# A change to a kernel

A Trainium2 kernel in Tile. Each change is traced through the code before it is run; then its result is given, and at the end why.

## The inputs

From the reference program:

~~~python
D_MODEL = 2048
BATCH = 1
SEQ = 256
DEPTH = 1
N_META = 16
HEAD_DIM = 64
RWKV_HEADS = 16
RWKV_WIDTH = RWKV_HEADS * HEAD_DIM
FOX_HEADS = 16
FOX_WIDTH = FOX_HEADS * HEAD_DIM
DECAY_LORA = 96
AAA_LORA = 96
GATE_LORA = 256
D_FF = -(-8 * D_MODEL // (3 * 256)) * 256
Q_BLOCK = 128
RMS_EPS = 1e-6
GN_EPS = 64e-5
ATTN_SCALE = HEAD_DIM ** -0.5
RWKV_SPLITS = (RWKV_WIDTH, 2 * RWKV_WIDTH, 3 * RWKV_WIDTH,
               3 * RWKV_WIDTH + DECAY_LORA, 3 * RWKV_WIDTH + DECAY_LORA + AAA_LORA)
RWKV_COLS = 3 * RWKV_WIDTH + DECAY_LORA + AAA_LORA + GATE_LORA
FOX_SPLITS = (FOX_WIDTH, 2 * FOX_WIDTH, 3 * FOX_WIDTH)
FOX_COLS = 3 * FOX_WIDTH + FOX_HEADS
N_IN = RWKV_COLS + FOX_COLS + 2 * D_MODEL
kernel_name = 'hybrid_rwkv7_fox_meta_gated_block'
F32 = jnp.float32
_drawn_inputs = setup_inputs
def setup_inputs(seed: int = 0) -> dict:
    key = jax.random.key(seed)
    ks = jax.random.split(key, 24)
    nrm = lambda k, shape, scale: jax.random.normal(k, shape, F32) * scale
    Dp = DEPTH
    return {
        'x': nrm(ks[0], (BATCH, SEQ, D_MODEL), 1.0),
        'meta_tokens': nrm(ks[1], (N_META, D_MODEL), 1.0),
        'norm1_g': 1.0 + nrm(ks[2], (Dp, D_MODEL), 0.05),
        'w_in': nrm(ks[3], (Dp, D_MODEL, N_IN), D_MODEL ** -0.5),
        'rwkv_mu': jax.random.uniform(ks[4], (Dp, RWKV_COLS), F32, 0.0, 1.0),
        'rwkv_w0': jax.random.uniform(ks[5], (Dp, RWKV_WIDTH), F32, -5.0, -1.0),
        'rwkv_w2': nrm(ks[6], (Dp, DECAY_LORA, RWKV_WIDTH), 0.5 * DECAY_LORA ** -0.5),
        'rwkv_a0': nrm(ks[7], (Dp, RWKV_WIDTH), 0.1),
        'rwkv_a2': nrm(ks[8], (Dp, AAA_LORA, RWKV_WIDTH), 0.5 * AAA_LORA ** -0.5),
        'rwkv_g2': nrm(ks[9], (Dp, GATE_LORA, RWKV_WIDTH), GATE_LORA ** -0.5),
        'rwkv_k_k': 0.85 + nrm(ks[10], (Dp, RWKV_WIDTH), 0.05),
        'rwkv_k_a': 1.0 + nrm(ks[11], (Dp, RWKV_WIDTH), 0.05),
        'rwkv_r_k': nrm(ks[12], (Dp, RWKV_HEADS, HEAD_DIM), 0.1),
        'rwkv_gn_w': 1.0 + nrm(ks[13], (Dp, RWKV_WIDTH), 0.05),
        'rwkv_gn_b': nrm(ks[14], (Dp, RWKV_WIDTH), 0.01),
        'fox_q_norm_g': 1.0 + nrm(ks[15], (Dp, HEAD_DIM), 0.05),
        'fox_k_norm_g': 1.0 + nrm(ks[16], (Dp, HEAD_DIM), 0.05),
        'fox_f_bias': jax.random.uniform(ks[17], (Dp, FOX_HEADS), F32, 1.0, 4.0),
        'w_branch_a': nrm(ks[18], (Dp, RWKV_WIDTH, D_MODEL), RWKV_WIDTH ** -0.5),
        'w_branch_b': nrm(ks[19], (Dp, FOX_WIDTH, D_MODEL), FOX_WIDTH ** -0.5),
        'w_o': nrm(ks[20], (Dp, D_MODEL, D_MODEL), D_MODEL ** -0.5),
        'norm2_g': 1.0 + nrm(ks[21], (Dp, D_MODEL), 0.05),
        'w_gate_up': nrm(ks[22], (Dp, D_MODEL, 2 * D_FF), D_MODEL ** -0.5),
        'w_down': nrm(ks[23], (Dp, D_FF, D_MODEL), D_FF ** -0.5),
    }
def setup_inputs(seed=0):
    import zlib
    import numpy as np
    out = dict(_drawn_inputs(seed))
    spreads = {}
    factors = {'rwkv_w2': 6.449,
     'rwkv_a0': 4.238,
     'rwkv_k_k': 21.54,
     'rwkv_k_a': 3.464,
     'rwkv_gn_w': 3.502,
     'rwkv_gn_b': 28.693,
     'fox_q_norm_g': 7.979,
     'fox_k_norm_g': 5.95}
    for name, (base, spread) in spreads.items():
        noise = np.random.default_rng([zlib.crc32(name.encode()), seed]).standard_normal(out[name].shape)
        drawn = base * np.exp(spread * noise) if base else spread * noise
        out[name] = __import__('jax').numpy.asarray(drawn.astype(out[name].dtype))
    for name, factor in factors.items():
        out[name] = (out[name] * factor).astype(out[name].dtype)
    return out
~~~

## The kernel

This version passes the check below. Parts that the changes do not touch are left out, as marked.

~~~python
import math
from contextlib import ExitStack
import concourse.bass as bass
import concourse.tile as tile
from concourse import mybir
from concourse._compat import with_exitstack
from concourse.masks import make_identity
F32 = mybir.dt.float32
F32R = mybir.dt.float32r
I32 = mybir.dt.int32
AF = mybir.ActivationFunctionType
ALU = mybir.AluOpType
AX = mybir.AxisListType
PSUM = bass.MemoryType.PSUM
DRAM = bass.MemoryType.DRAM
P = 128
D = 2048
NMETA = 16
T = 256
L = NMETA + T
HD = 64
MR = HD + NMETA
W = 1024
DFF = 5632
RMS_EPS = 1e-6
GN_EPS = 64e-5
KAPPA = math.exp(-0.5)
NEG = -1.0e30
R1, R2 = 0.703952253, 2.38924456
ROOT = 0.375 * R1
KT = D // P
C_FOX = 3520
C_FL = 6592
C_GATE = 6608
COLS = {}
NCOL = 0
for _n, _k in (("n1", 16), ("mu", 24), ("mu_w", 1), ("mu_a", 1), ("mu_g", 2), ("w0", 8), ("a0", 8), ("k_k", 8),
               ("k_a", 8), ("r_k", 8), ("gn_w", 8), ("gn_b", 8), ("q_g", 1), ("k_g", 1), ("n2", 16)):
    COLS[_n] = NCOL
    NCOL += _k
NLO = 464
RAWB = 4
WB = 4
ZB = 6
MB = 4
EB = 8
GATEB = 3
PSM = 4
WCOLS = 4 * L
PLACE = (0, 16, 24)
APART = (1, 32, 32)
PLACE_T = (8, 16)
SHIFT = 96
LANES = 108
BETWEEN = 2
MIX = 0.47
FAST = list(range(4, 14))
SLOW = [i for i in range(22) if i not in FAST]
ORDER = [SLOW[:4] + [i for pair in zip(FAST, SLOW[4:] + FAST[-1:]) for i in pair],
         SLOW[:1] + [i for pair in zip(FAST, SLOW[1:]) for i in pair] + SLOW[11:]]
# ... lines 61 to 67 stand in the diff
HOP = 3050
SPREAD = 12000
PREP = 5200
LANE = 24000
GAP = 250
HOLD = 3500
LERP = 2800
BIAS = 30000
STEP = 1000
NORM = 6500
SUMS = 3500
X_V = 1900
X_SC = 1600
X_EXP = 1100
X_DIV = 2600
X_PT = 2000
X_PT0 = 4400
Y_SQ = 1400
N_SUM = 2000
N_FIRST = 1800
N_ROOT = 3600
Y_KK = 2900
Y_DECAY = 1400
Y_AB = 6000
Y_MAT = 2900
Y_NEXT = 5200
Y_BONUS = 1200
Y_TRBK = 1400
Y_TRV = 1100
Y_TR0 = 1600
Y_RHS = 1400
Y_U = 1400
Y_XT = 1400
Y_QT = 1200
Y_GN = 1400
FORGET = 14000
SCALES = 2500
@with_exitstack
def hybrid_block(ctx, tc, A, out, dbg=None):
    nc = tc.nc
    dbg = dbg or {}
    x = A["x"][0]
    w_in = A["w_in"][0]
    def dump(name, ap):
        if name in dbg:
            nc.sync.dma_start(dbg[name], ap)
    cp = ctx.enter_context(tc.tile_pool(name="cp", bufs=1))
    wp = ctx.enter_context(tc.tile_pool(name="wp", bufs=1))
    psm = ctx.enter_context(tc.tile_pool(name="psm", bufs=PSM, space=PSUM))
    psa = ctx.enter_context(tc.tile_pool(name="psa", bufs=8 - PSM, space=PSUM))
    dp = ctx.enter_context(tc.tile_pool(name="dp", bufs=1, space=DRAM))
    def main_ps(name):
        return psm.tile([P, 512], F32, tag="main", name=name)
    def aux_ps(name):
        return psa.tile([P, 512], F32, tag="aux", name=name)
    ident = cp.tile([P, P], F32, tag="ident", name="ident")
    make_identity(nc, ident)
    bones = cp.tile([P, P], F32R, tag="bones", name="bones")
    bsum = cp.tile([P, 2], F32, tag="bsum", name="bsum")
    nc.gpsimd.memset(bsum, 0.0)
    mup = cp.tile([P, P], F32, tag="mup", name="mup")
    cmask = cp.tile([P, P], F32, tag="cmask", name="cmask")
    nc.gpsimd.memset(cmask, 0.0)
    nc.gpsimd.affine_select(out=cmask, in_=cmask, compare_op=ALU.is_ge, fill=NEG, base=0,
                            pattern=[[-1, P]], channel_multiplier=1)
    for h in range(2):
# ... lines 134 to 136 left out
        for i, op in enumerate((ALU.is_gt, ALU.is_ge)):
# ... lines 138 to 197 left out
    raw0 = wp.tile([P, 1024], F32, tag="raw", name="raw", bufs=RAWB)
# ... lines 199 to 209 left out
    def xsplit(i, m):
        k = 2 * i + m
        src, sc = (xs[i][:, m, :], vc("n1", k)) if k > 0 else (x0[:, :L], x0[:, L:])
        nc.scalar.activation(xh[:, k, :], src, AF.Copy, scale=sc)
        nc.vector.scalar_tensor_tensor(xl[:, k, :], src, sc, xh[:, k, :].bitcast(F32),
                                       op0=ALU.mult, op1=ALU.subtract)
    def squares(i):
        if i == 0:
            for m, src in enumerate((x0[:, :L], xs[0][:, 1, :])):
                nc.scalar.activation(xsum[:, m, :], src, AF.Square)
            return
        nc.scalar.activation(xs[i], xs[i], AF.Square)
        nc.vector.tensor_tensor(xsum, xsum, xs[i], op=ALU.add)
    def rsqrt_steps(pool, y, x, shape, tag):
        t = shape if pool is None else pool.tile(shape, F32, tag=tag, name=tag)
        nc.vector.tensor_scalar(y.bitcast(I32), x.bitcast(I32), -0.5, 1595932665.0, op0=ALU.mult, op1=ALU.add)
        nc.vector.tensor_tensor(t, y, y, op=ALU.mult)
        nc.vector.scalar_tensor_tensor(t, x, -1.0, t, op0=ALU.mult, op1=ALU.mult)
        nc.vector.scalar_tensor_tensor(y, t, R2, y, op0=ALU.add, op1=ALU.mult)
# ... lines 229 to 231 left out
        nc.vector.scalar_tensor_tensor(t, t, 10.0 / 3.0, t, op0=ALU.add, op1=ALU.mult)
        nc.vector.tensor_scalar(t, t, ROOT, 5.0 * ROOT, op0=ALU.mult, op1=ALU.add)
# ... lines 234 to 238 left out
    def rstd1():
        parts = [et(f"{n}1").bitcast(F32R) for n in ("xqh", "xql")]
        split(*parts, xsum)
        def back():
# ... lines 243 to 246 left out
            nc.vector.tensor_scalar(ms, ps, 1.0 / D, RMS_EPS, op0=ALU.mult, op1=ALU.add)
# ... lines 248 to 258 left out
    def wload(parts, n, between=None, lay=None):
        raw = wp.tile([P, 1024], F32, tag="raw", name="raw", bufs=RAWB)
        wh = wp.tile([P, WCOLS], F32R, tag="wh", name="wh", bufs=WB)
        wl = wp.tile([P, WCOLS], F32R, tag="wl", name="wl", bufs=WB)
        if lay is not None:
            (_, _, shape, ((_, src),)), = parts
            odd, *first = lay
            nc.sync.dma_start(raw.rearrange("p (k c) -> p k c", c=shape[1]), src)
            if odd is None:
                rr = raw.rearrange("p (r c) -> p r c", c=T)
                th, tl = (t.rearrange("p (r c) -> p r c", c=L)[:, :, s:s + T] for t, s in zip((wh, wl), first))
            else:
                rr = raw.rearrange("p (j q c) -> p q j c", q=2, c=shape[1])
                th, tl = ((t if odd else t[:, s:s + 1024]).rearrange("p (q e) -> p q e", q=2)
                          [:, :, odd and s:(odd and s) + 512].rearrange("p q (j c) -> p q j c", c=shape[1])
                          for t, s in zip((wh, wl), first))
            nc.scalar.activation(th, rr, AF.Copy)
            nc.vector.tensor_tensor(tl, rr, th.bitcast(F32), op=ALU.subtract)
            return [(th, tl)]
        res = []
        for prow, c0, shape, srcs in parts:
# ... lines 280 to 283 left out
            kw = {f"d{i}": d for i, d in enumerate(shape)}
            def v(t):
                return t[:prow, c0:c0 + size].rearrange(f"p ({names}) -> p {names}", **kw)
            for sel, src in srcs:
                nc.sync.dma_start(v(raw)[sel], src)
# ... lines 289 to 291 left out
            nc.scalar.activation(wh[:prow, cs_], raw[:prow, cs_], AF.Copy)
            nc.vector.tensor_tensor(wl[:prow, cs_], raw[:prow, cs_], wh[:prow, cs_].bitcast(F32), op=ALU.subtract)
# ... lines 294 to 296 left out
    def kblock(ap):
        return ap.rearrange("(k p) c -> p k c", p=P)
# ... lines 299 to 346 left out
    def run(jobs):
        for load, mul in jobs:
# ... lines 349 to 361 left out
    def halves(dst, ps):
        nc.scalar.activation(dst, ps[:, :T], AF.Copy)
        nc.vector.tensor_tensor(dst, dst, ps[:, T:], op=ALU.add)
    def cm_jobs(wap, nk, act, n0, n, post, alloc=main_ps, name="cm", two=True, lay=PLACE):
# ... lines 366 to 368 left out
        def mk(q):
            def load():
                return wload([(P, 0, [kb, cols], [((ALL,), kblock(wap[q * kb * P:(q + 1) * kb * P, :]))])], 1024,
# ... lines 372 to 391 left out
    def lerp(ps, rows, mucol, dst, full, later=None):
# ... lines 393 to 401 left out
        if later is None:
            nc.vector.tensor_tensor(d[:rows, :n], pr, cu, op=ALU.subtract)
        else:
            nc.gpsimd.tensor_tensor(d[:rows, :n], pr, cu, op=ALU.subtract)
        def finish():
            nc.vector.scalar_tensor_tensor(dst, d[:rows, :n], mucol, cu, op0=ALU.mult, op1=ALU.add)
# ... lines 408 to 415 left out
    def split(hi, lo_, src):
        nc.scalar.activation(hi, src, AF.Copy)
        nc.vector.tensor_tensor(lo_, src, hi.bitcast(F32), op=ALU.subtract)
# ... lines 419 to 430 left out
    def lora_jobs():
        box = []
        def mk(q):
            def load():
                raw = raw0 if q == 0 else wp.tile([P, 1024], F32, tag="raw", name="raw", bufs=RAWB)
                wh = wp.tile([P, WCOLS], F32R, tag="wh", name="wh", bufs=WB)
                wl = wp.tile([P, WCOLS], F32R, tag="wl", name="wl", bufs=WB)
                if q > 0:
                    nc.sync.dma_start(raw[:, :2 * NLO], A["lora"][q])
                if 0 < q < 7:
                    xload(q + 1)
                for k in range(2):
                    cs = slice(k * NLO, (k + 1) * NLO)
                    if q == 0 and k == 0:
                        nc.vector.tensor_copy(wh[:, cs], raw[:, cs])
                    xsplit(q, k)
                    if q > 0 or k > 0:
                        nc.scalar.activation(wh[:, cs], raw[:, cs], AF.Copy)
                    nc.vector.tensor_tensor(wl[:, cs], raw[:, cs], wh[:, cs].bitcast(F32), op=ALU.subtract)
# ... lines 450 to 453 left out
            def mul(w):
# ... lines 455 to 459 left out
                for k in range(2):
                    kt = q * 2 + k
                    if q == 0:
                        for i, (w_, x_) in enumerate(((wh, xh), (wh, xl), (wl, xh))):
                            for ps, c0, m, n0, n in outs:
                                nc.tensor.matmul(ps[:m, :n], w_[:, k, c0:c0 + m], x_[:, kt, n0:n0 + n],
# ... lines 466 to 472 left out
                if q == 7:
                    for i, rows in enumerate((96, 112)):
# ... lines 475 to 486 left out
    def lora_post(pw, pa, pg0, pg1):
# ... lines 488 to 490 left out
        split(twh, twl, tw[:96, :L])
        ad = zt_("ad")
        lerp(pa, 96, vc("mu_a")[:96], ad[:96, :L], True)
        split(adh, adl, ad[:96, :L])
        nc.vector.tensor_tensor(fl[flr, :], pa[flr, :L], rsb[flr], op=ALU.mult)
        nc.vector.tensor_scalar(fl[flr, :], fl[flr, :], vc("mu_a")[flr], None, op0=ALU.add)
        for i, pg in enumerate((pg0, pg1)):
# ... lines 498 to 500 left out
            split(sgh[:, i, :], sgl[:, i, :], sg[:, :T])
    def forget_gate():
# ... lines 503 to 507 left out
        nc.vector.scalar_tensor_tensor(fa[flr, :L], fl[flr, :], 0.0, fa[flr, :L], op0=ALU.min, op1=ALU.subtract)
        nc.vector.tensor_tensor_scan(fc[flr, :], ones[flr, 0:1].to_broadcast([16, L]),
                                     fa[flr, :L], 0.0, op0=ALU.mult, op1=ALU.add)
# ... lines 511 to 531 left out
    def head_sums(dst, sqs, name):
# ... lines 533 to 537 left out
        return [(dst[:, 4 * i:4 * i + 4], ps[:, 4 * i:4 * i + 4]) for i in range(2)]
    def head_norms(xs, root, dst, floor, name):
        parts = []
        for m in range(2):
            hi, lo_ = (zt_(f"{n}{name}{m}")[:, :L].bitcast(F32R) for n in ("nh", "nl"))
            split(hi, lo_, xs[m])
# ... lines 544 to 546 left out
        for m in range(2):
            ps = aux_ps(f"{name}{m}")[:, :L]
            for i, part in enumerate(parts[m]):
# ... lines 550 to 563 left out
        for m in range(2):
            nc.vector.tensor_tensor(xs[m], xs[m], zs[m], op=ALU.mult)
            nc.vector.scalar_tensor_tensor(ys[m], xs[m], -3.0, ys[m], op0=ALU.add, op1=ALU.mult)
            nc.vector.scalar_tensor_tensor(dst[:, m, :], ys[m], -0.5, dst[:, m, :], op0=ALU.mult, op1=ALU.mult)
    def rwkv_jobs(g):
# ... lines 569 to 572 left out
        jobs = []
        def post(nm, off, full):
            def f(pss):
                for m in range(2):
                    mc = vc("mu", off // P + g * 2 + m)
                    dst = box[nm]
                    lerp(pss[m], P, mc, dst[:, m, :] if full else dst[:, m, :T], full, box["done"])
            return f
        for nm, off, full in (("k", 1024, True), ("v", 2048, True), ("r", 0, False)):
            n0, n = (0, L) if full else (14, T + 2)
            jobs += cm_jobs(w_in[:, off + c0:off + c0 + 256], KT, xhl, n0, n, post(nm, off, full), name=f"{nm}{g}", lay=APART)
        def load():
            cs_ = slice(c0, c0 + 256)
            return wload([(96, 0, [2, 256], [((ALL, 0), A["rwkv_w2"][0][:, cs_]), ((ALL, 1), A["rwkv_a2"][0][:, cs_])]),
                          (P, 512, [2, 256], [((ALL,), kblock(A["rwkv_g2"][0][:, cs_]))])], 1024)
        def mul(w):
# ... lines 589 to 597 left out
            with tc.manual_schedule(engines={nc.scalar.engine}):
                for m in range(2):
                    nc.scalar.activation(gg[:, m, :], pgs[m], AF.Copy)
                for nm, i, dh, dl, bname in (("sig", 0, twh, twl, "w0"), ("aa", 1, adh, adl, "a0")):
                    dst = box[nm] = et(f"{nm}{g}")
                    for m in range(2):
# ... lines 604 to 606 left out
                        nc.scalar.activation(dst[:, m, :], ps, AF.Sigmoid, bias=vc(bname, 2 * g + m))
                nc.scalar.preload_act_table_set("natural_log_exp_and_others")
            spawn(rwkv_bg(g, box), HOP)
        jobs.append((load, mul))
        return jobs
    def hb(h):
# ... lines 613 to 615 left out
    def bcast(ap, n):
        return ap.unsqueeze(1).to_broadcast([P, n, ap.shape[1]])
    def rwkv_bg(g, box):
# ... lines 619 to 625 left out
        for m in range(2):
            nc.vector.tensor_scalar(kf[:, m, :], ag[:, m, :], 1.0, vi("k_a", m), op0=ALU.subtract, op1=ALU.mult)
        nc.vector.scalar_tensor_tensor(kf, kf, 1.0, kr, op0=ALU.add, op1=ALU.mult)
# ... lines 629 to 636 left out
        yield from head_norms([sq[:, m, :] for m in range(2)], root, kk,
                              lambda x_, ps: nc.vector.tensor_scalar(x_, ps, 1e-24, None, op0=ALU.max), f"ss{g}")
        yield Y_KK
        cs = et(f"cs{g}")
        for m in range(2):
            nc.vector.tensor_tensor_scan(cs[:, m, :], scanm, sg_[:, m, :], 0.0, op0=ALU.mult, op1=ALU.add)
        dd = et(f"dd{g}")
        ex = sg_
        nc.vector.tensor_tensor(ex, cs, sg_, op=ALU.subtract)
# ... lines 646 to 656 left out
        def scaled(i, src):
            body = lambda t: t[:, :, NMETA:].rearrange("p m (c t) -> p m c t", t=HD)
            nc.vector.tensor_tensor(bk[:, :, :, i, :], body(src), body(di), op=ALU.mult)
            nc.vector.tensor_tensor(bk0[:, :, i, 0:NMETA], src[:, :, 0:NMETA], di[:, :, 0:NMETA], op=ALU.mult)
# ... lines 661 to 670 left out
        split(*parts, sq[:, :, :T])
# ... lines 672 to 675 left out
        for m in range(2):
            pss = [aux_ps(f"mat{g}{m}{h}") for h in range(2)]
            for c in range(4):
                for h in range(2):
                    pe_mm(pss[h][:, c * P:(c + 1) * P], bk[hb(h), m, c].rearrange("p x t -> p (x t)"),
                                     ar[hb(h), :, m, tok(c)], start=True, stop=True)
            for h in range(2):
                nc.vector.tensor_tensor(NK[:, h, 4 * m:4 * m + 4, :], pss[h].rearrange("p (c w) -> p c w", w=P),
                                        bcast(mup, 4), op=ALU.mult)
# ... lines 685 to 687 left out
        for m in range(2):
            for h in range(2):
                pe_mm(pss[h][:MR, m * NMETA:(m + 1) * NMETA], bk0[hb(h), m].rearrange("p x t -> p (x t)")[:, :MR],
                      ar[hb(h), 0, m, 0:NMETA], start=True, stop=True)
# ... lines 692 to 710 left out
        for h in range(2):
            for m in range(2):
                nc.gpsimd.tensor_copy(NK[0:HD, h, 4 * m:4 * m + 4, 0:HD],
                                      ar[hb(h), 0, m, NMETA:].rearrange("p (c t) -> p c t", t=HD))
        yield Y_NEXT
        bo = ot(f"bo{g}")
        for m in range(2):
            ps = aux_ps(f"bs{g}{m}")[:, :T]
            for i, part in enumerate(parts):
# ... lines 720 to 722 left out
            nc.gpsimd.tensor_scalar(bo[:, m, :], bo[:, m, :], vi("gn_b", m), None, op0=ALU.add)
# ... lines 724 to 740 left out
        for cc in range(2):
            nc.scalar.activation(SV[HD:, :, cc::2, :].rearrange("p h i d -> p i h d"),
                                 ps[hb(cc), :].rearrange("p (i h d) -> p i h d", h=2, d=HD), AF.Copy)
# ... lines 744 to 759 left out
        for s_ in range(31):
# ... lines 761 to 764 left out
            nc.vector.tensor_tensor(xv, xv, tv, op=ALU.add)
# ... lines 766 to 777 left out
        def step(c, S, BK, SV, NK, X, Y):
# ... lines 779 to 784 left out
            for m, h in mh:
                pe_mm(ps[hb(h), m * HD:(m + 1) * HD], NK[:, h, ii(m), 0:HD], SV[:, h, ii(m), :],
# ... lines 787 to 791 left out
            for m, h in mh:
                pe_mm(ps[hb(h), m * HD:(m + 1) * HD], X[hb(h), ii(m), :], R[hb(h), m, :],
                                 start=True, stop=True)
            if not first:
                psy = aux_ps(f"y{g}{c}")
                for m, h in mh:
                    pe_mm(psy[hb(h), m * HD:(m + 1) * HD], ar[hb(h), 1, m, tok(c)], S0[hb(h), m, :],
# ... lines 799 to 802 left out
            if not last:
                ps = aux_ps(f"s{g}{c}")
                for m, h in mh:
                    pe_mm(ps[hb(h), m * HD:(m + 1) * HD], BK[:, h, ii(m), :], SV[:, h, ii(m), :],
                                     start=True, stop=True)
            if not first:
                for m, h in mh:
                    pe_mm(psy[hb(h), m * HD:(m + 1) * HD], NK[:, h, ii(m), HD:], SV[:, h, ii(m), :],
                          start=False, stop=True, skip=True)
            if not last:
                S2 = st_(f"S{g}{c}")
                dcb = dc[:, :, c + 1:c + 2].to_broadcast([P, 2, HD])
                src = pv2(ps)
                if not first:
                    Sa = st_(f"Sa{g}{c}")
                    nc.vector.tensor_tensor(Sa, src, S0, op=ALU.add)
                    src = Sa
                for h in range(2):
                    nc.vector.tensor_tensor(SVm[0:HD, h, c + 1:c + 6:4, :], src[hb(h)], dcb[hb(h)], op=ALU.mult)
                nc.vector.tensor_tensor(S2, src, dcb, op=ALU.mult)
# ... lines 823 to 855 left out
        nc.vector.tensor_reduce(s1, Y, axis=AX.X, op=ALU.add)
        nc.vector.tensor_scalar(s1, s1, 1.0 / HD, None, op0=ALU.mult)
        nc.vector.tensor_tensor(Y, Y, s1.unsqueeze(2).to_broadcast([P, 8, HD]), op=ALU.subtract)
# ... lines 859 to 861 left out
        nc.vector.tensor_reduce(s2, ysq, axis=AX.X, op=ALU.add)
        nc.vector.tensor_scalar(s1, s2, 1.0 / HD, GN_EPS, op0=ALU.mult, op1=ALU.add)
# ... lines 864 to 870 left out
        for cc in range(2):
            for h in range(2):
                dst = yg[hb(h)].rearrange("p m (e f t) -> p m e f t", f=2, t=HD)[:, :, :, cc, :]
                src = ps[hb(cc), :].rearrange("p (m e h t) -> p m e h t", m=2, e=2, h=2)[:, :, :, h, :]
                if h == cc:
                    nc.scalar.activation(dst, src, AF.Copy)
                else:
                    nc.vector.tensor_copy(dst, src)
        for m in range(2):
            nc.vector.scalar_tensor_tensor(yg[:, m, :], yg[:, m, :], vi("gn_w", m), bo[:, m, :],
                                           op0=ALU.mult, op1=ALU.add)
# ... lines 882 to 890 left out
    def fox_jobs(g):
# ... lines 892 to 895 left out
        jobs = []
# ... lines 897 to 901 left out
        def q_norms(sqs):
            for i, (d, ps) in enumerate(head_sums(hs, sqs, f"fss{g}")):
                nc.vector.tensor_scalar(d, ps, 1.0 / HD, eps1[:, i:i + 1], op0=ALU.mult, op1=ALU.add)
# ... lines 905 to 907 left out
        def k_norms(sqs):
# ... lines 909 to 911 left out
            yield from head_norms(sqs, root, kn,
                                  lambda x_, ps: nc.vector.scalar_tensor_tensor(
                                      x_, ps, 1.0 / HD, epsw, op0=ALU.mult, op1=ALU.add), f"fk{g}")
            ready.append(1)
        def post(dst, n):
            def f(pss):
                sqs = []
                for m in range(2):
                    ps = pss[m]
                    if dst is vv:
                        nc.scalar.activation(dst[:, m, :], ps[:, :n], AF.Copy)
                        continue
                    sq = sqf(m)
                    if dst is qn:
                        halves(dst[:, m, :], ps)
                        nc.scalar.activation(sq[:, :n], dst[:, m, :], AF.Square)
                    else:
                        nc.scalar.activation(sq, ps[:, :n], AF.Square)
                        nc.scalar.activation(dst[:, m, :], ps[:, :n], AF.Copy, scale=qk8)
                    sqs.append(sq)
                if dst is vv:
                    spawn(fox_bg(g, qn, kn, vv, hs, hr, ready), HOP)
                else:
                    spawn((q_norms if dst is qn else k_norms)(sqs), SUMS)
            return f
        for off, dst, n0, n in ((0, qn, NMETA, T), (1024, kn, 0, L), (2048, vv, 0, L)):
            jobs += cm_jobs(w_in[:, off + c0:off + c0 + 256], KT, xhl, n0, n, post(dst, n), name=f"f{off}{g}",
                            lay=PLACE if dst is qn else APART)
        return jobs
    def fox_bg(g, qn, kn, vv, hs, hr, ready):
# ... lines 942 to 959 left out
        def biases(m):
# ... lines 961 to 964 left out
            for h in range(2):
                for t, b_ in enumerate((b1[:, h, :], bias[:, h, :])):
                    nc.gpsimd.tensor_scalar(b_, bias[:, h, :NMETA + (t + 1) * P], cq[:, t, h0 + h:h0 + h + 1],
                                            hs[:, qc(t, m, h)], op0=ALU.add, op1=ALU.mult)
            nc.gpsimd.tensor_tensor(b1[:, :, d0], b1[:, :, d0], cmb, op=ALU.add)
            nc.gpsimd.tensor_tensor(bias[:, :, d1], bias[:, :, d1], cmb, op=ALU.add)
            return b1, bias
        nq = [NMETA + P, L]
        def scores(m, b1, bias):
# ... lines 974 to 976 left out
            for t in range(2):
                for h in range(2):
                    pe_mm(pss[h][:, cq_[t]], qn[hb(h), m, t * P:(t + 1) * P], kn[hb(h), m, :nq[t]],
                          start=True, stop=True)
            for t in range(2):
                n = nq[t]
                for h in range(2):
# ... lines 984 to 986 left out
                    nc.vector.tensor_tensor_reduce(s[:, :n], pss[h][:, cq_[t]], bb, 1.0, -3.0e38, op0=ALU.add,
# ... lines 988 to 996 left out
        for m in range(2):
# ... lines 998 to 1018 left out
            for i in range(3):
                for h in range(2):
                    vs = slice(m * P + h * HD, m * P + (h + 1) * HD)
                    o = po[hb(h), :T]
# ... lines 1023 to 1036 left out
    todo = [(j, b) for j in range(8) for b in range(2)]
# ... lines 1038 to 1044 left out
    def gate_jobs():
        j, b = todo.pop(0)
        def post(pss):
            for m in range(2):
                if gt is None:
# ... lines 1050 to 1052 left out
                    spilled.add((j, b))
# ... lines 1054 to 1062 left out
    while len(todo) > 1:
# ... lines 1064 to 1079 left out
    def split_group(g):
        for dst, src in ((yas, ya), (ybs, yb)):
            gs = slice(2 * g, 2 * g + 2)
            split(dst[:, gs, 0, NMETA:], dst[:, gs, 1, NMETA:], src[:, gs])
    def branch_jobs(j):
# ... lines 1085 to 1088 left out
        jobs = []
        def post(b):
            def f(pss):
                if b == 0:
                    tf = tl.rearrange("p b m t -> p (b m) t")
                    nc.vector.tensor_tensor(tf, tf, bcast(rsb[:, NMETA:], 4), op=ALU.mult)
# ... lines 1095 to 1097 left out
                if b == 1:
                    nc.vector.tensor_tensor(tl[:, 0], tl[:, 0], tl[:, 1], op=ALU.add)
                    split(mgh[:, 2 * j:2 * j + 2, :], mgl[:, 2 * j:2 * j + 2, :], tl[:, 0])
            return f
        for b, (wn, act) in enumerate((("w_branch_a", yas), ("w_branch_b", ybs))):
            jobs += cm_jobs(A[wn][0][:, j * 256:(j + 1) * 256], 8, act, NMETA, T, post(b),
                            alloc=aux_ps, name=f"br{b}{j}", two=False, lay=APART)
        return jobs
    ahead = gate_jobs()
    for g, job in enumerate(ahead):
        run([job])
# ... lines 1109 to 1130 left out
    def sums_of_tokens(sr, name, u0, u1, turned):
        (a11, a21), (a12, a22) = ((u[:, :P], u[:, P:]) for u in (u0, u1))
        sx = sr[:, 1].bitcast(F32)
        if turned:
            for n, x_, y_ in ((0, a21, a22), (1, sx[:, 0], a11)):
                nc.vector.scalar_tensor_tensor(sx[:, n], x_, -1.0, y_, op0=ALU.mult, op1=ALU.subtract)
        else:
            for n, x_, y_, op in ((0, a21, a22, ALU.add), (1, sx[:, 0], a11, ALU.subtract)):
                nc.vector.tensor_tensor(sx[:, n], x_, y_, op=op)
        for n, x_, y_ in ((2, a11, a21), (3, a12, sx[:, 1])):
            nc.vector.tensor_tensor(sx[:, n], x_, y_, op=ALU.subtract)
        yield LATER
        split(sr[:, 0], sr[:, 1], sx)
        d = dp.tile([P, 2, 4, P], F32, tag=name, name=name)
        nc.gpsimd.dma_start(d, sr.bitcast(F32))
        return d
    hsd = []
    def tm_jobs(wap, nk, ah, al, post, name, lay=PLACE_T):
        box = []
        def mk(q):
            def load():
                return wload([(P, 0, [2, 512], [((ALL,), kblock(wap[q * 256:(q + 1) * 256, :]))])], 1024,
                             lay=(None, *lay))
            def mul(w):
# ... lines 1155 to 1157 left out
                end = q == nk // 2 - 1
                for k, t in ((0, 0), (1, 0), (0, 1), (1, 1)):
# ... lines 1160 to 1167 left out
                    if end and k == 1:
# ... lines 1169 to 1171 left out
    for j in range(4):
        js = slice(j * 512, (j + 1) * 512)
        nc.sync.dma_start(hh[:, :, js], x[:, js].rearrange("(t p) c -> p t c", p=P))
        def post(t, ps, j=j, js=js):
            nc.vector.tensor_tensor(hh[:, t, js], ps, hh[:, t, js], op=ALU.add)
# ... lines 1177 to 1182 left out
            for k in range(4 * j, 4 * j + 4):
# ... lines 1184 to 1188 left out
                split(hts[:, k, 0, NMETA:], hts[:, k, 1, NMETA:], tmp)
                tmps.append(tmp)
                if k % 2:
                    sr = wo.tile([P, 2, 4, P], F32R, tag="hs", name=f"hs{k // 2}r", bufs=2)
                    sums = sums_of_tokens(sr, f"hs{k // 2}", *tmps[-2:], True)
# ... lines 1194 to 1200 left out
    nc.vector.tensor_reduce(rs2, ss2, axis=AX.X, op=ALU.add)
    ms2 = hp.tile([P, 2], F32, tag="ms2", name="ms2")
    nc.vector.tensor_scalar(ms2, rs2, 1.0 / D, RMS_EPS, op0=ALU.mult, op1=ALU.add)
    rsqrt_small(hp, rs2, ms2, [P, 2], "rst2")
    wo_pool.__exit__(None, None, None)
    mg_pool.__exit__(None, None, None)
    ys_pool.__exit__(None, None, None)
    y_pool.__exit__(None, None, None)
    ap_pool = tc.tile_pool(name="ap", bufs=1, side="right", reuse_waits="tile")
    acp = ap_pool.__enter__()
    NF = DFF // P
    act = {}
    def room(half, j, name, dtype=F32):
        return acp.tile([P, 4, T], dtype, tag=f"{half}{j}", name=name)
    def act_of(j):
        if j not in act:
            act[j] = [room(half, j, f"ac{half}{j}", F32R) for half in "hl"]
        return act[j]
    wgu = A["w_gate_up"][0]
    ssd = {}
    gu_pool = tc.tile_pool(name="gu", bufs=1, reuse_waits="tile")
    gu = gu_pool.__enter__()
    obs = gu.tile([P, 2, P], F32, tag="bu", name="ob")
    for tag, n, dtype, bufs in (("bv", 256, F32, 1), ("fh", 784, F32R, 1), ("fl", 784, F32R, 1), ("ub", 1024, F32, 1),
                                ("hb", 1024, F32, 1), ("fr", 1024, F32, 2)):
        gu.tile([P, n], dtype, tag=tag, name=f"{tag}0", bufs=bufs)
    for t in range(2):
        nc.vector.tensor_copy(obs[:, t], rs2[:, t:t + 1].to_broadcast([P, P]))
    def spread():
        prb = aux_ps("prb")[:, :T]
        for t in range(2):
            pe_tr(prb[:, t * P:(t + 1) * P], obs[:, t], ident)
        nc.vector.tensor_copy(rsb2, prb)
        return
        yield
    spawn(spread(), SPREAD)
    def home(t):
        return t.rearrange("p (a n c) -> p a n c", a=2, n=4)
    homes = [home(gu.tile([P, 1024], F32R, tag=f"home{i}", name=f"home{i}")) for i in (2, 3, 0, 1)]
    homes = homes[2:] + homes[:2]
    for j in PLAIN[-2:]:
        homes += [home(room(half, j, f"home{half}{j}", F32R).rearrange("p m c -> p (m c)")) for half in "hl"]
    def gates_of(j):
        return room(*(("l", BLOCK[-1]) if j == PLAIN[-2] else ("h", j)), f"gates{j}")
    def plain_jobs(j):
        gs = []
        rb = bcast(rsb2, 4)
        def post_gate(pss):
            g = gates_of(j)
            gs.append(g)
            for m in range(4):
                halves(g[:, m], pss[m])
            def rest():
                nc.vector.tensor_tensor(g, g, rb, op=ALU.mult)
                yield LATER
                nc.scalar.activation(g, g, AF.Silu)
            spawn(rest(), LATER)
        def post_up(pss):
            ub = gu.tile([P, 4, T], F32, tag="ub", name=f"ub{j}")
            for m in range(4):
                halves(ub[:, m], pss[m])
            def rest():
                nc.vector.tensor_tensor(ub, ub, gs[0], op=ALU.mult)
                yield LATER
                split(*act_of(j), ub)
                for i in range(2):
                    if 2 * j + i in FAST:
                        yield LATER
                        shape = "p (a n c) -> p a n c"
                        if i == 0 and j < PLAIN[-2]:
                            sr = room("l", BLOCK[-1], f"ss{2 * j + i}r", F32R).rearrange("p m c -> p (m c)")
                        else:
                            sr = gu.tile([P, 1024], F32R, tag="hb", name=f"ss{2 * j + i}r")
                        ssd[2 * j + i] = yield from sums_of_tokens(sr.rearrange(shape, a=2, n=4), f"ss{2 * j + i}",
                                                                   ub[:, 2 * i], ub[:, 2 * i + 1], False)
            spawn(rest(), LATER)
        return (cm_jobs(wgu[:, j * 512:(j + 1) * 512], KT, hts, NMETA, T, post_gate, name=f"gt{j}")
                + cm_jobs(wgu[:, DFF + j * 512:DFF + (j + 1) * 512], KT, hts, NMETA, T, post_up, alloc=aux_ps if j == PLAIN[-1] else main_ps, name=f"up{j}"))
    def token(i, k, t):
        at = NMETA + t * P
        return tuple(hts[:, 2 * i + k, a, at:at + P] for a in range(2))
    def block_jobs(j):
        gbs = []
        def group(col, post, name):
            box = []
            def mk(i):
                src = wgu[i * 256:(i + 1) * 256, col + j * 512:col + (j + 1) * 512]
                first, end = i == 0, i == KT // 2 - 1
                raws = []
# ... lines 1290 to 1301 stand in the diff
                    w = [wp.tile([P, WCOLS], F32R, tag=t, name=t, bufs=WB)[:, c:c + 1024]
                         for t, c in zip(("wh", "wl"), PLACE_T)]
                    split(*w, raws[0])
                    return w
                def product(at, a, w, n, opens=False, closes=False):
                    o = box[0][at]
                    hi, lo_ = (x_[:, n * 256:(n + 1) * 256] for x_ in w)
                    nc.tensor.matmul(o, a[0], hi, start=first and opens, stop=False, skip_group_check=True)
                    nc.tensor.matmul(o, a[1], hi, start=False, stop=False, skip_group_check=True)
                    nc.tensor.matmul(o, a[0], lo_, start=False, stop=end and closes, skip_group_check=True)
                    slot(3 * 256 / 2.4)
                def s_of(n):
                    return tuple(homes[i][:, a, n, :] for a in range(2))
                def mul0(w):
                    if first:
                        b = [aux_ps(f"{name}{n}") for n in range(4)]
# ... lines 1318 to 1330 stand in the diff
            return [mk(i) for i in range(KT // 2)]
# ... lines 1332 to 1338 stand in the diff
                nc.vector.tensor_tensor(o, a, b, op=ALU.add)
        def post_gate(ps):
            gb = gates_of(j).rearrange("p (t m) c -> p t (m c)", t=2)
            gbs.append(gb)
            sums(gb, ps, f"bg{j}")
            def rest():
                for t in range(2):
                    nc.scalar.activation(gb[:, t], gb[:, t], AF.Silu, scale=rs2[:, t:t + 1])
                return
                yield
            spawn(rest(), 2 * LATER)
        def post_up(ps):
            hb = gu.tile([P, 2, 512], F32, tag="hb", name=f"hb{j}")
            sums(hb, ps, f"bh{j}")
            def turn():
                nc.vector.tensor_tensor(hb, hb, gbs[0], op=ALU.mult)
                yield FOLD
                pts = [aux_ps(f"bt{j}{b}") for b in range(2)]
                for b, pt in enumerate(pts):
                    for m in range(2):
                        for t in range(2):
                            c = (2 * b + m) * P
                            pe_tr(pt[:, m * T + t * P:m * T + (t + 1) * P], hb[:, t, c:c + P], ident)
                yield LATER
                for b, pt in enumerate(pts):
                    split(*(t[:, 2 * b:2 * b + 2] for t in act_of(j)), pt.rearrange("p (m t) -> p m t", m=2))
            spawn(turn(), LATER)
        return [group(0, post_gate, f"bg{j}"), group(DFF, post_up, f"bh{j}")]
    def nudge(w):
        lo_ = w[0][1]
        while len(lo_.shape) > 2:
            lo_ = lo_[:, 0]
        nc.gpsimd.tensor_copy(hp.tile([P, 1], F32, tag="nudge", name="nudge"), lo_[:, 0:1].bitcast(F32))
    firm = tc.manual_schedule(engines={e.engine for e in (nc.tensor, nc.vector, nc.scalar, nc.gpsimd, nc.sync)})
    firm.__enter__()
# ... lines 1374 to 1383 stand in the diff
        w = load()
        queue.append((mul, w))
        if len(queue) > AHEAD:
            mul, v = queue.pop(0)
            mul(v)
# ... lines 1389 to 1395 stand in the diff
    drain()
    firm.__exit__(None, None, None)
    wdn = A["w_down"][0]
    fast = FAST
    def tokens(i, k, t):
        return [a[:, 2 * (i % 2) + k, t * P:(t + 1) * P] for a in act_of(i // 2)]
    finish_job()
    gu_pool.__exit__(None, None, None)
    ht_pool.__exit__(None, None, None)
    dn_pool = tc.tile_pool(name="dnp", bufs=1, reuse_waits="tile")
    dn = dn_pool.__enter__()
    sst = dn.tile([P, len(fast), 2, 3, P], F32R, tag="sst", name="sst")
    hh = dn.tile([P, 2, D], F32, tag="hh", name="hh2")
    def sums_of(i):
        nc.gpsimd.dma_start(sst[:, fast.index(i)], ssd[i][:, :, :3])
        for a, t in enumerate(tokens(i, 0, 1)):
            nc.gpsimd.dma_start(t, ssd[i][:, a, 3])
    def a_of(i, k, t):
        return tokens(i, k, t)
    def s_of(i, n):
        return a_of(i, 0, 1) if n == 3 else tuple(sst[:, fast.index(i), a, n, :] for a in range(2))
    def rows(ap):
        return ap.rearrange("p (r c) -> p r c", c=T)
    def product(ps, a, w, half, first, last):
        o = ps.rearrange("p (a c) -> p a c", a=2)
        hi, lo_ = (x_[:, 2 * half:2 * half + 2] for x_ in w)
        nc.tensor.matmul(o, a[0], hi, start=first, stop=False)
        nc.tensor.matmul(o, a[1], hi, start=False, stop=False)
        nc.tensor.matmul(o, a[0], lo_, start=False, stop=last)
        slot(3 * 512 / 2.4)
    def split_tiles():
        return [wp.tile([P, WCOLS], F32R, tag=t, name=t, bufs=WB).rearrange("p (r c) -> p r c", c=L)[:, :, s:s + T]
                for t, s in zip(("wh", "wl"), PLACE_T)]
    def slow_jobs(i, cg, cs, end):
        def mk(x_):
            def load():
                j = 2 * cg + x_
                return wload([(P, 0, [2, 512], [((ALL,), kblock(wdn[i * 256:(i + 1) * 256, j * 512:(j + 1) * 512]))])],
                             1024, lay=(None, *PLACE_T))
            def mul(w):
                if not cs:
                    cs.extend(main_ps(f"dn{cg}{n}") for n in range(4))
                first = i == ORDER[cg][0]
                for t in range(2):
                    for k in range(2):
                        product(cs[2 * t + x_], a_of(i, k, t), w[0], k, first and k == 0, end and k == 1)
                    if end:
                        post(cg, t, x_, cs[2 * t + x_])
            return load, mul
        return [mk(0), mk(1)]
    def fetch(i, cg):
        q = dn.tile([P, 2, 1024], F32, tag="q", name=f"q{cg}{i}", bufs=2)
        for k in range(2):
            nc.sync.dma_start(q[:, k, :], wdn[i * 256 + k * P:i * 256 + (k + 1) * P, cg * 1024:(cg + 1) * 1024])
        return q
    def fast_jobs(i, cg, q, cs, ps, end):
        ts = []
        def tile_of():
            ts.append(dn.tile([P, 2, 512], F32, tag="tt", name="tt", bufs=2))
            return ts[-1]
        def half_split(src, n=4):
            w = split_tiles()
            split(*(t[:, :n] for t in w), rows(src)[:, :n])
            return w
        def load0():
            w = half_split(q[:, 0], 2)
            nc.vector.tensor_tensor(tile_of(), q[:, :, 512:], q[:, 0].rearrange("p (x c) -> p x c", x=2),
                                    op=ALU.subtract)
            return w
        def load1():
            w = half_split(q[:, 1])
            t = tile_of()
            nc.vector.tensor_tensor(t[:, 0], q[:, 1, 512:], ts[0][:, 0], op=ALU.subtract)
            nc.vector.tensor_tensor(t[:, 1], q[:, 1, :512], t[:, 0], op=ALU.subtract)
# ... lines 1470 to 1475 left out
        def mul0(w):
            if not ps:
                ps.extend(aux_ps(f"dnp{cg}{n}") for n in range(4))
            product(ps[0], a_of(i, 0, 0), w, 0, first, end)
        def mul1(w):
            product(cs[1], s_of(i, 3), w, 1, False, False)
            product(cs[0], a_of(i, 1, 0), w, 0, False, False)
        def mul2(w):
            product(ps[1], s_of(i, 0), w, 0, first, end)
            product(ps[3], s_of(i, 2), w, 1, first, end)
        def mul3(w):
            product(ps[2], s_of(i, 1), w, 0, first, end)
            product(cs[2], a_of(i, 1, 1), w, 1, False, False)
            if end:
                sums_of_products(cg, ps)
        return [(load0, mul0), (load1, mul1), (load2, mul2), (load3, mul3)]
    def scaled(t, o, x_):
        nc.vector.scalar_tensor_tensor(o, x_, rs2[:, t:t + 1], o, op0=ALU.mult, op1=ALU.add)
    def sums_of_products(cg, ps):
        p1, p5, p6, p7 = ps
        h11, h12, h21, h22 = (hh[:, t, (2 * cg + x_) * 512:(2 * cg + x_ + 1) * 512] for t in range(2) for x_ in range(2))
        u = dn.tile([P, 512], F32, tag="u", name=f"u{cg}", bufs=1)
        nc.scalar.activation(u, p1, AF.Copy)
        nc.vector.tensor_tensor(u, p6, u, op=ALU.add)
        for o, x_ in ((h11, p1), (h12, p5), (h12, u)):
            scaled(0, o, x_)
        nc.vector.tensor_tensor(u, p7, u, op=ALU.add)
        for o, x_ in ((h22, p5), (h21, u), (h22, u)):
            scaled(1, o, x_)
    def post(cg, t, x_, ps):
        j = 2 * cg + x_
# ... lines 1507 to 1529 left out
    for cg in range(2):
        cs, ps = [], []
        for i in ORDER[cg]:
            if i in QUICK[cg]:
                at = quads.index((i, cg)) + 1
                if at < len(quads):
                    got[quads[at]] = fetch(*quads[at])
# ... lines 1537 to 1598 left out
~~~

## The check

Each version is built for the chip and then run in the instruction-level simulator with its race detector on. The run must end, and the outputs must be finite and agree with the reference within bounds. A version can fail by a data race, a semaphore race, a deadlock, NaN or inf, wrong values, a read of memory that it has not written, or a refusal by the build. The simulator fills memory that was never written with NaN and refuses most reads of bytes that still belong to an earlier tile. Tile gives a tile its slot at its first write; tiles of one tag take their slots in the order in which the code first writes them, while other ready work may be reordered; a deadlock over slots is found when the kernel is built. The race detector takes semaphore waits and drains, with what follows from them, as order. Queue order serves between TensorE's matmuls and transposes, except in the row-tile case below; on another engine it does not order a compute instruction's write after an earlier compute instruction's read, whatever the distance. It also counts as data races, when nothing orders them, two engines on one PSUM bank and 32-partition quadrant, reads included; two matmuls from different row tiles of one tiling mode into one bank and quadrant; and two Pool instructions in which different Q7 cores both read or both write the same 16 partitions, the cores being counted from each operand's start partition. A wait on an engine's compute instruction covers its earlier compute instructions. Most reads of SBUF or PSUM bytes last written under another tensor's name are refused, padding included.

## Change 1, to the kernel above

~~~diff
--- before.py
+++ after.py
@@ -61,7 +61,7 @@
 QUICK = [FAST[:-1], FAST]
 PLAIN = list(range(8))
 BLOCK = list(range(8, 11))
-STARTS = (6, 23, 42, 59, 78, 95)
+SPANS = ((8, 26), (28, 43), (45, 60), (62, 77), (79, 94), (96, 114))
 FOLD = 6000
 AHEAD = 3
 LATER = 2500
@@ -1290,12 +1290,14 @@
                 def load0():
                     raw = gu.tile([P, 1024], F32, tag="fr", name="fr", bufs=2)
                     raws.append(raw)
-                    nc.sync.dma_start(raw.rearrange("p (k c) -> p k c", c=512), kblock(src))
+                    rn = raw.rearrange("p (n c) -> p n c", c=256)
+                    for k, to in enumerate((rn[:, 0::3], rn[:, 1:3])):
+                        nc.sync.dma_start(to, src[k * P:(k + 1) * P, :].rearrange("p (x c) -> p x c", x=2))
                     w = [gu.tile([P, 784], F32R, tag=t, name=t)[:, c:c + 768] for t, c in zip(("fh", "fl"), PLACE_T)]
-                    split(*w, raw[:, 256:])
-                    b12, b11, b22, b21 = (raw[:, n * 256:(n + 1) * 256] for n in range(4))
-                    for o, x_, y_, op in ((b11, b11, b12, ALU.subtract), (b12, b22, b12, ALU.subtract),
-                                          (b22, b22, b11, ALU.add), (b21, b21, b22, ALU.subtract)):
+                    split(*w, raw[:, :768])
+                    b11, b21, b22, b12 = (raw[:, n * 256:(n + 1) * 256] for n in range(4))
+                    nc.vector.tensor_tensor(rn[:, 0::3], rn[:, 0::2], bcast(b12, 2), op=ALU.subtract)
+                    for o, x_, y_, op in ((b22, b22, b11, ALU.add), (b21, b21, b22, ALU.subtract)):
                         nc.vector.tensor_tensor(o, x_, y_, op=op)
                     return w
                 def load1():
@@ -1318,13 +1320,13 @@
                         box.append({n: b[c // 2][:, (c % 2) * 256:(c % 2 + 1) * 256]
                                     for c, n in enumerate(("p1", "c12", "c11", None, "p7", "p5", "p6", "c21"))})
                     product("p1", token(i, 0, 0), w, 0, True)
-                    product("c12", s_of(3), w, 1, False, True)
-                    product("c11", token(i, 1, 0), w, 2, True, True)
+                    product("c12", s_of(3), w, 2, False, True)
+                    product("c11", token(i, 1, 0), w, 1, True, True)
                 def mul1(w):
-                    product("p7", s_of(2), w, 0, True)
-                    product("p5", s_of(0), w, 1, False, True)
+                    product("p7", s_of(2), w, 3, True)
+                    product("p5", s_of(0), w, 0, False, True)
                     product("p6", s_of(1), w, 2, True)
-                    product("c21", token(i, 1, 1), w, 3, False, True)
+                    product("c21", token(i, 1, 1), w, 1, False, True)
                     if end:
                         post(box[0])
                 return [(load0, mul0), (load1, mul1)]
@@ -1332,7 +1334,7 @@
         def sums(dst, ps, name):
             u, v = (gu.tile([P, 256], F32, tag=n, name=f"{name}{n}") for n in ("bu", "bv"))
             def at(t, x_):
-                return dst[:, t, 256 * (1 - x_):256 * (2 - x_)]
+                return dst[:, t, 256 * x_:256 * (x_ + 1)]
             nc.scalar.activation(u, ps["p1"], AF.Copy)
             for o, a, b in ((at(0, 0), ps["c11"], u), (u, ps["p6"], u), (v, ps["p5"], u), (at(0, 1), ps["c12"], v),
                             (u, ps["p7"], u), (at(1, 0), ps["c21"], u), (at(1, 1), ps["p5"], u)):
@@ -1374,10 +1376,12 @@
     plain = [job for j in PLAIN for job in plain_jobs(j)]
     groups = [g for j in BLOCK for g in block_jobs(j)]
     todo, at = [], 0
-    for n, g in zip(STARTS, groups):
-        for i, job in enumerate(job for block in g for job in block):
-            todo += plain[at:n + i] + [job]
-            at = n + i
+    for (n, end), g in zip(SPANS, groups):
+        jobs = [job for block in g for job in block]
+        spare = [p for p in range(end, n, -1) if p % 8][1:2 * (end - n + 1 - len(jobs)):2]
+        for p, job in zip([p for p in range(n, end + 1) if p not in spare], jobs):
+            todo += plain[at:p] + [job]
+            at = p
     todo += plain[at:]
     queue, loads = [], list(zip(homes, hsd))
     for n, (load, mul) in enumerate(todo):
@@ -1389,7 +1393,7 @@
         if loads and isinstance(w[0], tuple):
             if n > 1:
                 nudge(w)
-            if n % 2 or n == 0 or n > STARTS[0]:
+            if n % 2 or n == 0 or n > SPANS[0][0]:
                 nc.gpsimd.dma_start(*loads.pop(0))
     for mul, v in queue:
         mul(v)
~~~

### Trace

1. The hunks in order.
   - `STARTS` becomes `SPANS`, six inclusive position ranges.
   - `load0` now uses two DMAs into slices of `fr`, reorders the four 256-column quarters, and merges two subtractions into one broadcast subtraction.
   - `mul0`/`mul1` change quarter indices n. The PSUM regions are unchanged.
   - `sums` changes the column half in `at`.
   - The interleave of block jobs with plain jobs is rebuilt. This moves uses of gu tags `hb`, `ub`, `fh`, `fl`, `fr` and of the four aux banks relative to each other.
   - The guard of the `loads` DMA uses `SPANS[0][0]` = 8 instead of 6.

2. Does each weight quarter land where it is read? For k=0, `rn[:, 0::3]` is quarters 0 and 3, holding x=0 and x=1. For k=1, `rn[:, 1:3]` is quarters 1 and 2. The unpack `b11, b21, b22, b12` names 0..3 correctly. Source and destination are both [128, 2, 256]. Both DMAs precede `split(*w, raw[:, :768])`, which reads quarters 0..2, all written.

3. Is the merged subtraction correct and legal? Its output is quarters (0,3), in0 is (0,2) and in1 is quarter 3 twice, with shape [P,2,256] from `bcast`. The first half gives b11-b12 in quarter 0, and the second gives b22-b12 in quarter 3. Quarter 3 is read for the first half before it is overwritten, and then elementwise at the same address. The Trainium skill's VectorE page gives fp32 `tensor_tensor` only the 1x mode, so no second port runs ahead. Then quarter 2 = b22+b11-b12 and quarter 1 = b21 minus that, equal to the old four results.

4. Do the indices follow?
   - In `mul0`, p1 takes 0=b11, c12 takes 2=b22 and c11 takes 1=b21. The tile is 768 wide and n reaches at most 2.
   - In `mul1`, p7 takes 3=b22-b12, p5 takes 0=b11-b12, p6 takes 2 and c21 takes 1, the same operands as before.
   - Old names had the column halves swapped and `at` used `1 - x_`. Now both are straight, so the values agree.
   - The opens/closes flags are unchanged: p1, c11, p7 and p6 each start their bank, and the partner half has start=False.

5. Are all sixteen jobs of a group placed? (8,26) has 19 positions. The candidate list is 26,25,23,22,21,20..., and slice [1:6:2] gives 25, 22, 20. Sixteen positions remain. (28,43), (45,60), (62,77) and (79,94) have sixteen, with the empty slice [1:0:2]. (96,114) has spares 113, 110, 108, so its block jobs sit at 96..107, 109, 111, 112, 114. None is lost.

6. Where are the plain posts? A 512-column matrix with 1024 elements per load takes two k blocks per job. That is eight jobs per half and sixteen per j, 128 in all. The up half of j ends at plain job 16j+15: 47, 63, 79, 95, 111 for j=2..6. The body of `cm_jobs` is left out. Its operand shapes imply about 8*(512+256)/2.4 = 2560 ns per job, taken here as an estimate.

7. Do the aux banks survive the shorter gap after an up group? It was 4 plain jobs (38 to 42) and is now 2 (43 to 45). `turn` transposes at about LATER+FOLD = 8500 after the post. The new group's `mul0` runs at 5120..6080 and first-writes only two banks. Plain 45 ends near 8640 and `mul1` follows to 9920. The two `bt` tiles therefore come near the start of `mul1`, with about two banks left. Their splits on ScalarE and VectorE need only the transposes, so this may be a stall. The exact emission point depends on left-out `slot` code, so the place stays tight but unproved.

8. Does tag `hb` survive? It has one buffer and two users. `post_up` of a block takes it: `hb = gu.tile([P, 2, 512], F32, tag="hb"...)`, held from `sums` until the transposes at about 8500 later. Plain `rest` takes it for `sr` when `i == 0 and j < PLAIN[-2]` is false. PLAIN[-2] is 6, so j=6 uses `hb` for both i=0 (12 in FAST) and i=1 (13 in FAST).

9. First block, post at position 43: plain 47 posts about 16000 later and its `sr` is later still, clear of `hb`. Middle block, post at 77: plain 79 posts about 8640 later, i=0 goes to `room`, and the `hb` use for i=1 follows several LATER delays on, after the transposes. Both are clear.

10. Last block, with plain 111 posting at time 0. `rest` multiplies at about 2500, splits `ub` at 5000, and after another `yield LATER` first-writes `sr` at about 7500. Its `split(sr[:, 0], sr[:, 1], sx)` comes at 10000. The i=1 use runs from about 12500 to 15000. Meanwhile the block job at 112 costs 960, plains 112 and 113 cost 5120 and the block job at 114 costs 1280. Its `post_up` thus writes `hb` at about 7360, multiplies at 9860 and transposes at 15860. In the old order that post stood at position 110, before plain 110 and 111. Its transposes, 8500 later, preceded the `sr` write at 5120+7500 = 12620.

11. What follows from the overlap? All engines are in `firm`, so VectorE keeps written order. If `hb` is written first, the `sx` write waits for its slot, which frees only after the transposes. They need `nc.vector.tensor_tensor(hb, hb, gbs[0], ...)`, written later on the same VectorE queue: a cycle. If `sr` is written first, `sums` waits on VectorE for the release of `sr`. That release needs the VectorE half of its split and the DMA after it, both written behind `sums`: again a cycle. A small timing error at 7360 against 7500 only selects which cycle occurs. Escape would need the block post before about 5000, so that its multiply is written before the first `sr` write, or after about 15000.

12. Remaining places. `n > SPANS[0][0]` leaves the `loads` DMAs at the same n; they write `homes` before `s_of` reads them in position-8 jobs. Eight loads pop at n=0,1,3,5,7 and then every index past 8, for jobs with tuple weights. The first block `mul1` that reads a home is popped after index 13. By then n=9, 10 and 11 have served as far as the tuple test allows. Tile orders a write before a read only when it is written earlier, and the printed order leaves little slack but shows no fault. The upper half of plain 7 uses aux banks from plain 120, after position 114.

13. The algebra, layout and slice legality hold. The certain-looking fault is the single `hb` slot, which the last block and the j=6 sums now claim at once on an in-order VectorE queue. The aux-bank squeeze of step 7 would fail the same way. The forecast is a slot deadlock found while the kernel is built, with the left-out clock code as the main doubt.

Verdict before the run: it deadlocks (chance of passing: 27 in 100).

### Result

The version deadlocked.

~~~text
DeadlockException: Deadlock detected!
Tile ss12r_14663 (needed by I-14664, InstTensorTensor from kernel.py::1139) is waiting for a slot of tag 'hb' of pool 'gu' (bufs=1); all of that tag's slots are held by hb10_14644.
Tile raw_14800 (needed by I-14803, InstDMACopy from kernel.py::266) is waiting for a slot of tag 'raw' (without tag= or offset=, a tile's tag is its name) of pool 'wp' (bufs=4); all of that tag's slots are held by raw_14683, raw_14709, raw_14736, raw_14772.
If the tiles on a line above must be live at the same time, raise bufs= for their tag or give some of them another tag.
  line 1599, in kernel: with _tile.TileContext(nc) as tc:
~~~

## Trying a fix

Steps 10 and 11 found it, first branch: hb10_14644 holds the one slot of tag 'hb' while ss12r_14663 waits at I-14664; raw_14800 likely queues behind. The end 114 in SPANS sets it off; ending the last span at 110 frees hb first.

~~~diff
--- before.py
+++ after.py
@@ -62,5 +62,5 @@
 PLAIN = list(range(8))
 BLOCK = list(range(8, 11))
-SPANS = ((8, 26), (28, 43), (45, 60), (62, 77), (79, 94), (96, 114))
+SPANS = ((8, 26), (28, 43), (45, 60), (62, 77), (79, 94), (95, 110))
 FOLD = 6000
 AHEAD = 3
~~~

Positions 95 to 110 hold sixteen jobs with an empty spare slice, as in the passing kernel. The hb transposes come about 8500 after the post, the first sr write about 12620. The group now starts one plain job after 94, but sums of the gate group are written earlier, so its aux banks should free without a cycle. The earlier spans seem already scheduled. Left-out clock code and a later hidden fault remain the risk. Chance of passing: 88 in 100.

The patched version passed the check.

The patched version passed, so ending the last span at 110 cures the fault for the check; it was not run on a chip. The estimates 8500 and 12620 stay unmeasured, the `slot` and `spawn` code that they rest on being left out. The patch gives up that span's spare positions 108, 110 and 113, and the gap from 94 shrinks by one plain job. The j=6 sums still share `hb` with the block, so a later post could bring the fault back.

## Why change 1 failed

The deciding rule comes from the code and the message: one slot, a fixed queue order under `firm`, and a release that needs an instruction written behind the waiter. What protected these lines before the change was the position 95+15 = 110, ahead of plains 110 and 111: by the trace's estimate the block's buffer was finished before the j=6 sums were first written.

On a chip. The build stops while the instructions are being ordered, so no program exists and nothing reaches a chip.

The trace in hindsight. Steps 8, 10 and 11 decided it, and the message shows the holder and the waiter of the first of step 11's two cycles. It names neither the multiply nor the transposes; that they stand behind the wait follows from step 10's times. The sums of step 10 recount: 960+5120+1280 = 7360 against 3*2500 = 7500. The first rests on step 6's estimated 2560 ns, the second on three times `LATER`, and when either is emitted depends on unseen `slot` code.

In step 12 the hedge "as far as the tuple test allows" takes out index 10: it is a block job whose `w[0]` is a tile, so it pops no load. Its "leaves little slack" is false: home 0 is sent at n=0, and the first reader, `mul0` with `s_of(3)`, is popped at index 11.

Step 13's "would fail the same way" rests on step 7's open guess. The message names no aux tile, and the patched version keeps the 43-to-45 gap and passes, which settles that doubt there.

To carry over. When jobs of a fixed-order schedule are moved, list every user of each tag whose slots can run out. Check that nothing a holder's release needs, directly or through other queues, stands behind the next user's first write on that write's queue. Writing the holder's last reader, and what feeds it, before that first write is a simple way to meet this.
